# Reordered start-up activation loads, and the S5 input turn-around spread over two ticks and two engines

A Trainium2 kernel in Tile, reviewed for correctness before it was run.

## The reference

~~~python
import math
import jax, jax.numpy as jnp
from jax import lax
import numpy as np
D_MODEL = 2048
BATCH = 1
SEQ = 256
DEPTH = 1
CHUNK = 64
S5_WIDTH = 1024
S5_GROUP_WIDTH = 16
S5_GROUPS = S5_WIDTH // S5_GROUP_WIDTH
S5_STATE = 64
SGU_WIDTH = 1024
SGU_HEADS = 8
SGU_HEAD_DIM = SGU_WIDTH // SGU_HEADS
MLP_CHUNK = 128
MIX_IN = S5_WIDTH + 2 * SGU_WIDTH
D_FF = 5632
NORM_EPS = 1e-6
DT_MIN = 1e-3
DT_MAX = 1e-1
kernel_name = 'hybrid_s5_sgu_macaron_block'
def rms_norm(x, g):
    xf = x.astype(jnp.float32)
    y = xf * lax.rsqrt(jnp.mean(xf * xf, axis=-1, keepdims=True) + NORM_EPS)
    return (y * g.astype(jnp.float32)).astype(x.dtype)
def layer_norm(x, g, b):
    xf = x.astype(jnp.float32)
    mu = jnp.mean(xf, axis=-1, keepdims=True)
    var = jnp.mean(jnp.square(xf - mu), axis=-1, keepdims=True)
    y = (xf - mu) * lax.rsqrt(var + NORM_EPS)
    return (y * g.astype(jnp.float32) + b.astype(jnp.float32)).astype(x.dtype)
def swiglu_ffn(h, w_gate, w_up, w_down):
    return (jax.nn.silu(h @ w_gate) * (h @ w_up)) @ w_down
def _complex_affine_combine(e1, e2):
    a1r, a1i, b1r, b1i = e1
    a2r, a2i, b2r, b2i = e2
    ar = a2r * a1r - a2i * a1i
    ai = a2r * a1i + a2i * a1r
    br = a2r * b1r - a2i * b1i + b2r
    bi = a2r * b1i + a2i * b1r + b2i
    return (ar, ai, br, bi)
def s5_mixer(u, a_re, a_im, log_dt, b_re, b_im, c_re, c_im, d_skip, w_glu, b_glu):
    bsz, seq, _ = u.shape
    uf = u.astype(jnp.float32).reshape(bsz, seq, S5_GROUPS, S5_GROUP_WIDTH)
    lam_re = a_re.astype(jnp.float32)
    lam_im = a_im.astype(jnp.float32)
    dt = jnp.exp(log_dt.astype(jnp.float32))[:, None]
    decay = jnp.exp(lam_re * dt)
    abar_re = decay * jnp.cos(lam_im * dt)
    abar_im = decay * jnp.sin(lam_im * dt)
    denom = lam_re * lam_re + lam_im * lam_im
    num_re = abar_re - 1.0
    num_im = abar_im
    k_re = (num_re * lam_re + num_im * lam_im) / denom
    k_im = (num_im * lam_re - num_re * lam_im) / denom
    bu_re = jnp.einsum('blgc,gpc->blgp', uf, b_re.astype(jnp.float32))
    bu_im = jnp.einsum('blgc,gpc->blgp', uf, b_im.astype(jnp.float32))
    in_re = k_re * bu_re - k_im * bu_im
    in_im = k_re * bu_im + k_im * bu_re
    a_r = jnp.broadcast_to(abar_re, in_re.shape)
    a_i = jnp.broadcast_to(abar_im, in_re.shape)
    _, _, x_re, x_im = lax.associative_scan(
        _complex_affine_combine, (a_r, a_i, in_re, in_im), axis=1)
    y = (jnp.einsum('blgp,gcp->blgc', x_re, c_re.astype(jnp.float32))
         - jnp.einsum('blgp,gcp->blgc', x_im, c_im.astype(jnp.float32))
         + d_skip.astype(jnp.float32) * uf)
    y = jax.nn.gelu(y.reshape(bsz, seq, S5_WIDTH)).astype(u.dtype)
    return y * jax.nn.sigmoid(y @ w_glu + b_glu)
def sgu_mixer(uv, ln_g, ln_b, w_s, b_s):
    u, v = jnp.split(jax.nn.gelu(uv), 2, axis=-1)
    v = layer_norm(v, ln_g, ln_b)
    bsz, seq, _ = v.shape
    n_chunks = seq // MLP_CHUNK
    v = v.reshape(bsz, n_chunks, MLP_CHUNK, SGU_HEADS, SGU_HEAD_DIM)
    blk = jnp.arange(MLP_CHUNK) // CHUNK
    mask = blk[:, None] >= blk[None, :]
    ws = jnp.where(mask[None], w_s, jnp.zeros((), w_s.dtype))
    mixed = jnp.einsum('hts,bnshc->bnthc', ws, v) + jnp.transpose(b_s)[:, :, None]
    return u * mixed.reshape(bsz, seq, SGU_WIDTH)
def setup_inputs(seed: int = 0) -> dict:
    key = jax.random.key(seed)
    keys = iter(jax.random.split(key, 40))
    L = DEPTH
    D = D_MODEL
    def nrm(shape, scale):
        return scale * jax.random.normal(next(keys), shape, jnp.float32)
    x = nrm((BATCH, SEQ, D), 1.0)
    ffn1_norm = 1.0 + nrm((L, D), 0.02)
    ffn1_w_gate = nrm((L, D, D_FF), D ** -0.5)
    ffn1_w_up = nrm((L, D, D_FF), D ** -0.5)
    ffn1_w_down = nrm((L, D_FF, D), D_FF ** -0.5)
    mix_norm = 1.0 + nrm((L, D), 0.02)
    w_in = nrm((L, D, MIX_IN), D ** -0.5)
    n_idx = jnp.arange(S5_STATE, dtype=jnp.float32)
    s5_a_re = -0.5 + nrm((L, S5_GROUPS, S5_STATE), 0.01)
    s5_a_im = math.pi * n_idx + nrm((L, S5_GROUPS, S5_STATE), 0.01)
    s5_log_dt = math.log(DT_MIN) + jax.random.uniform(
        next(keys), (L, S5_GROUPS), jnp.float32) * (math.log(DT_MAX) - math.log(DT_MIN))
    s5_b_re = nrm((L, S5_GROUPS, S5_STATE, S5_GROUP_WIDTH), (2 * S5_GROUP_WIDTH) ** -0.5)
    s5_b_im = nrm((L, S5_GROUPS, S5_STATE, S5_GROUP_WIDTH), (2 * S5_GROUP_WIDTH) ** -0.5)
    s5_c_re = nrm((L, S5_GROUPS, S5_GROUP_WIDTH, S5_STATE), S5_STATE ** -0.5)
    s5_c_im = nrm((L, S5_GROUPS, S5_GROUP_WIDTH, S5_STATE), S5_STATE ** -0.5)
    s5_d = nrm((L, S5_GROUPS, S5_GROUP_WIDTH), 1.0)
    s5_w_glu = nrm((L, S5_WIDTH, S5_WIDTH), S5_WIDTH ** -0.5)
    s5_b_glu = nrm((L, S5_WIDTH), 0.01)
    sgu_ln_g = 1.0 + nrm((L, SGU_WIDTH), 0.02)
    sgu_ln_b = nrm((L, SGU_WIDTH), 0.01)
    sgu_w_s = nrm((L, SGU_HEADS, MLP_CHUNK, MLP_CHUNK), 0.05)
    sgu_b_s = 1.0 + nrm((L, SGU_HEADS, MLP_CHUNK), 0.05)
    w_branch_a = nrm((L, S5_WIDTH, D), S5_WIDTH ** -0.5)
    w_branch_b = nrm((L, SGU_WIDTH, D), SGU_WIDTH ** -0.5)
    w_gate = nrm((L, D, 2 * D), D ** -0.5)
    b_gate = nrm((L, 2 * D), 0.01)
    w_out = nrm((L, D, D), D ** -0.5)
    ffn2_norm = 1.0 + nrm((L, D), 0.02)
    ffn2_w_gate = nrm((L, D, D_FF), D ** -0.5)
    ffn2_w_up = nrm((L, D, D_FF), D ** -0.5)
    ffn2_w_down = nrm((L, D_FF, D), D_FF ** -0.5)
    final_norm = 1.0 + nrm((D,), 0.02)
    return {
        'x': x,
        'ffn1_norm': ffn1_norm, 'ffn1_w_gate': ffn1_w_gate, 'ffn1_w_up': ffn1_w_up,
        'ffn1_w_down': ffn1_w_down,
        'mix_norm': mix_norm, 'w_in': w_in,
        's5_a_re': s5_a_re, 's5_a_im': s5_a_im, 's5_log_dt': s5_log_dt,
        's5_b_re': s5_b_re, 's5_b_im': s5_b_im, 's5_c_re': s5_c_re, 's5_c_im': s5_c_im,
        's5_d': s5_d, 's5_w_glu': s5_w_glu, 's5_b_glu': s5_b_glu,
        'sgu_ln_g': sgu_ln_g, 'sgu_ln_b': sgu_ln_b, 'sgu_w_s': sgu_w_s, 'sgu_b_s': sgu_b_s,
        'w_branch_a': w_branch_a, 'w_branch_b': w_branch_b,
        'w_gate': w_gate, 'b_gate': b_gate, 'w_out': w_out,
        'ffn2_norm': ffn2_norm, 'ffn2_w_gate': ffn2_w_gate, 'ffn2_w_up': ffn2_w_up,
        'ffn2_w_down': ffn2_w_down,
        'final_norm': final_norm,
    }
def reference(x, ffn1_norm, ffn1_w_gate, ffn1_w_up, ffn1_w_down, mix_norm, w_in,
              s5_a_re, s5_a_im, s5_log_dt, s5_b_re, s5_b_im, s5_c_re, s5_c_im, s5_d,
              s5_w_glu, s5_b_glu, sgu_ln_g, sgu_ln_b, sgu_w_s, sgu_b_s,
              w_branch_a, w_branch_b, w_gate, b_gate, w_out,
              ffn2_norm, ffn2_w_gate, ffn2_w_up, ffn2_w_down, final_norm):
    for i in range(DEPTH):
        h = rms_norm(x, ffn1_norm[i])
        x = x + 0.5 * swiglu_ffn(h, ffn1_w_gate[i], ffn1_w_up[i], ffn1_w_down[i])
        h = rms_norm(x, mix_norm[i])
        proj = h @ w_in[i]
        u_a = proj[..., :S5_WIDTH]
        uv_b = proj[..., S5_WIDTH:]
        y_a = s5_mixer(u_a, s5_a_re[i], s5_a_im[i], s5_log_dt[i], s5_b_re[i], s5_b_im[i],
                       s5_c_re[i], s5_c_im[i], s5_d[i], s5_w_glu[i], s5_b_glu[i])
        y_b = sgu_mixer(uv_b, sgu_ln_g[i], sgu_ln_b[i], sgu_w_s[i], sgu_b_s[i])
        gates = jax.nn.sigmoid(h @ w_gate[i] + b_gate[i])
        g_a, g_b = jnp.split(gates, 2, axis=-1)
        merged = g_a * (y_a @ w_branch_a[i]) + g_b * (y_b @ w_branch_b[i])
        x = x + merged @ w_out[i]
        h = rms_norm(x, ffn2_norm[i])
        x = x + 0.5 * swiglu_ffn(h, ffn2_w_gate[i], ffn2_w_up[i], ffn2_w_down[i])
    return rms_norm(x, final_norm)
_drawn_inputs = setup_inputs
def setup_inputs(seed=0):
    import zlib
    import numpy as np
    out = dict(_drawn_inputs(seed))
    spreads = {}
    factors = {'ffn1_norm': 6.186,
     'mix_norm': 5.698,
     's5_a_re': 64.0,
     's5_a_im': 32.368,
     's5_log_dt': 32.952,
     's5_b_re': 45.488,
     's5_b_im': 45.824,
     's5_c_re': 44.76,
     's5_c_im': 44.928,
     's5_b_glu': 64.0,
     'sgu_ln_g': 35.248,
     'sgu_ln_b': 64.0,
     'sgu_b_s': 3.648,
     'b_gate': 37.985,
     'ffn2_norm': 21.521,
     'final_norm': 7.662}
    for name, (base, spread) in spreads.items():
        noise = np.random.default_rng([zlib.crc32(name.encode()), seed]).standard_normal(out[name].shape)
        drawn = base * np.exp(spread * noise) if base else spread * noise
        out[name] = __import__('jax').numpy.asarray(drawn.astype(out[name].dtype))
    for name, factor in factors.items():
        out[name] = (out[name] * factor).astype(out[name].dtype)
    return out
~~~

## The kernel before

This version passed the check below.

Parts that the change does not touch are left out, as marked.

~~~python
import math
from contextlib import ExitStack
import concourse.bass as bass
import concourse.tile as tile
from concourse import mybir
from concourse._compat import with_exitstack
from concourse.masks import make_identity
F32 = mybir.dt.float32
F32R = mybir.dt.float32r
BF16 = mybir.dt.bfloat16
AF = mybir.ActivationFunctionType
ALU = mybir.AluOpType
AX = mybir.AxisListType
PSUM = bass.MemoryType.PSUM
DRAM = bass.MemoryType.DRAM
P = 128
D = 2048
T = 256
DFF = 5632
KD = D // P
KF = DFF // P
EPS = 1e-6
N = 512
SUB = 2048
LOOK = 2
NRAW = 3
NSPL = 3
GROUPS1 = (3, 4, 4)
GROUPS2 = (4, 4, 3)
MAGIC = 12582912.0
# ... lines 31 to 35 left out
PI_IN = 3.1415925
NPAIR = 32
GP = 8
NG = NPAIR // GP
HALF = (slice(0, 64), slice(64, 128))
WARM = 10
# ... lines 42 to 44 left out
def kernel_body(
    ctx: ExitStack,
    tc: tile.TileContext,
    xt: bass.AP,
    xk: bass.AP,
    vec: bass.AP,
# ... lines 51 to 74 left out
):
    nc = tc.nc
    act, dve, pe, pool = nc.scalar, nc.vector, nc.tensor, nc.gpsimd
    cst = ctx.enter_context(tc.tile_pool(name="cst", bufs=1))
    ev = ctx.enter_context(tc.tile_pool(name="ev", bufs=1))
    wp = ctx.enter_context(tc.tile_pool(name="wp", bufs=1))
    hp = ctx.enter_context(tc.tile_pool(name="hp", bufs=1))
    dr = ctx.enter_context(tc.tile_pool(name="dr", bufs=1, space=DRAM))
    ps = ctx.enter_context(tc.tile_pool(name="ps", bufs=3, space=PSUM))
    ms = ctx.enter_context(tc.tile_pool(name="ms", bufs=2, space=PSUM))
    ctx.enter_context(tc.manual_schedule())
    x_sb = cst.tile([P, 2, D], F32, name="x_sb")
    vec_sb = cst.tile([P, 56], F32, name="vec_sb")
    dsk_sb = cst.tile([P, NPAIR], F32, name="dsk_sb")
    ident = cst.tile([P, P], F32, name="ident")
    eps_t = cst.tile([P, 1], F32, name="eps_t")
    ssq = cst.tile([P, 2, 4], F32, name="ssq")
    rho4 = cst.tile([P, NPAIR], F32, name="rho4")
# ... lines 93 to 95 left out
    def add(w, a=0, n=None):
        chunks.extend(w[i] for i in range(a, w.shape[0] if n is None else a + n))
    def braided(w, a, n, jobs):
        for i in range(jobs):
# ... lines 100 to 102 left out
    def strands(n):
        return 2 if n == 4 else 3
    def add_ffn(wg, wu, wd, groups, first):
        j, d = 0, 0
        for n in groups:
            for _ in range(n):
# ... lines 109 to 111 left out
                elif j == 0:
# ... lines 113 to 115 left out
                    add(wu, 3, 1)
                else:
                    add(wg, 4 * i, 4)
                    add(wu, 4 * i, 4)
# ... lines 120 to 137 left out
    NSUB = len(chunks)
    raws, splits = {}, {}
    st = dict(load=0, split=0, sub=0, off=0, tick=0)
    def load_to(i):
        while st["load"] <= min(i, NSUB - 1):
            j = st["load"]
            t = wp.tile([P, SUB], F32, tag="raw", name="raw", bufs=NRAW)
            nc.sync.dma_start(out=t, in_=chunks[j])
            raws[j] = t
            st["load"] += 1
    def split_piece(hi, lo, r, s):
        act.activation(out=hi[:, s], in_=r[:, s], func=AF.Copy)
        dve.tensor_tensor(out=lo[:, s], in0=r[:, s], in1=f(hi[:, s]), op=ALU.subtract)
    def split_to(i, parts=1):
        while st["split"] <= min(i, NSUB - 1):
# ... lines 153 to 155 left out
            hi = wp.tile([P, SUB], F32R, tag="whi", name="whi", bufs=NSPL)
            lo = wp.tile([P, SUB], F32R, tag="wlo", name="wlo", bufs=NSPL)
# ... lines 158 to 165 left out
    credit = [0.0, 0.5]
    def at(delta, fn):
        hooks.setdefault(st["tick"] + delta, []).append(fn)
    def flush():
# ... lines 170 to 187 left out
            credit[0] = 0.0
        st["tick"] += 1
    def take(n):
        if st["off"] % N == 0:
            tick()
        hi, lo = splits[st["sub"]]
        a = st["off"]
        st["off"] += n
        if st["off"] == SUB:
            st["off"] = 0
            st["sub"] += 1
        return hi[:, a:a + n], lo[:, a:a + n]
    def drain():
        while fillers:
            for _ in fillers.pop(0):
                pass
    def new_acc():
        return ps.tile([P, 2, N], F32, tag="acc", name="acc")
    def step(acc, lhs, k, first, last):
        hi, lo = take(N)
        for h in range(2):
            t = slice(h * P, h * P + P)
            pe.matmul(acc[:, h, :], lhsT=lhs[:, k, 0, t], rhs=hi, start=first, stop=False)
            pe.matmul(acc[:, h, :], lhsT=lhs[:, k, 0, t], rhs=lo, start=False, stop=False)
            pe.matmul(acc[:, h, :], lhsT=lhs[:, k, 1, t], rhs=hi, start=False, stop=last)
    def job(lhs, kt, evac):
        acc = new_acc()
        for k in range(kt):
            step(acc, lhs, k, k == 0, k == kt - 1)
        pend.append(lambda: evac(acc))
    def braid(jobs, between=None):
        accs = [new_acc() for _ in jobs]
        for (lhs, kt, _), acc in zip(jobs, accs):
            for k in range(kt - 4):
                step(acc, lhs, k, k == 0, False)
        if between:
            between()
        for (lhs, kt, evac), acc in zip(jobs, accs):
            for k in range(kt - 4, kt):
                step(acc, lhs, k, False, k == kt - 1)
            pend.append(lambda evac=evac, acc=acc: evac(acc))
    def ws_pair(rhs, kt, evac):
        acc = new_acc()
        for u in range(2):
            a = acc[:, u, :T]
            for k in range(kt):
                hi, lo = take(P)
                pe.matmul(a, lhsT=hi, rhs=rhs[:, k, 0, :], start=k == 0, stop=False)
                pe.matmul(a, lhsT=hi, rhs=rhs[:, k, 1, :], start=False, stop=False)
                pe.matmul(a, lhsT=lo, rhs=rhs[:, k, 0, :], start=False, stop=k == kt - 1)
        pend.append(lambda: evac(acc))
    def tmp():
        return ev.tile([P, 2, N], F32, tag="t", name="t", bufs=2)
    def small():
        return ev.tile([P, 8], F32, tag="sm", name="sm", bufs=2)
    def split2(dst, src, c=slice(0, T)):
        act.activation(out=dst[:, :, 0, c], in_=src, func=AF.Copy)
        dve.tensor_tensor(out=dst[:, :, 1, c], in0=src, in1=f(dst[:, :, 0, c]), op=ALU.subtract)
    def split_gain(dst, src, g, k):
        act.activation(out=dst[:, 0], in_=src, func=AF.Copy, scale=g[:, k:k + 1])
        dve.scalar_tensor_tensor(out=dst[:, 1], in0=src, scalar=g[:, k:k + 1],
                                 in1=f(dst[:, 0]), op0=ALU.mult, op1=ALU.subtract)
    def turned(src, c0, put):
        for b in range(2):
            q = ms.tile([P, 2, T], F32, tag="ms", name="q")
            for i in range(2):
                for h in range(2):
                    c = c0 + (2 * b + i) * P
                    pe.transpose(q[:, i, h * P:h * P + P], src[:, h, c:c + P], ident)
            put(b, q)
    def half_tile(name):
        return ev.tile([P, N], F32, tag="half", name=name, bufs=2)
    def turned_dma(src, put, wait):
        tt = tmp()
        for h in range(2):
            dve.transpose(out=tt[:, h, :], in_=src[:, h, :])
        d = dr.tile([4, 32, 2, 4, P], F32, tag="turn", name="turn", bufs=2)
        dv = d.rearrange("b j h k (a i) -> a j (h k) b i", a=4)
        for a in range(4):
            pool.dma_start(out=dv[a], in_=tt[32 * a:32 * a + 32].rearrange("j h (k b i) -> j (h k) b i", k=4, b=4))
        w = []
        for h in range(2):
            w.append(half_tile("w").rearrange("p (k t) -> p k t", k=4))
            pool.dma_start(out=w[h].rearrange("p k t -> p (k t)"),
                           in_=d[:, :, h].rearrange("b j k t -> (b j) (k t)"))
        at(wait, lambda: put(w))
    def split_turned(dst):
        def put(w):
            for h in range(2):
                split2(dst, w[h], slice(h * P, h * P + P))
        return put
    def rsqrt(dst, q, n, scratch):
        act.activation(out=dst, in_=q, func=AF.Sqrt, scale=1.0 / n, bias=eps_t)
        dve.reciprocal(dst, dst)
        dve.scalar_tensor_tensor(out=scratch, in0=q, scalar=EPS * n, in1=dst,
                                 op0=ALU.add, op1=ALU.mult)
        dve.scalar_tensor_tensor(out=scratch, in0=scratch, scalar=-0.5 / n, in1=dst,
                                 op0=ALU.mult, op1=ALU.mult)
        dve.scalar_tensor_tensor(out=dst, in0=scratch, scalar=1.5, in1=dst,
                                 op0=ALU.add, op1=ALU.mult)
    def square(m, h):
        j = ev.tile([P, N], BF16, tag="junk", name="junk", bufs=1)
        act.activation(out=j, in_=x_sb[:, h, m * N:m * N + N], func=AF.Square,
                       accum_out=ssq[:, h, m:m + 1])
    def rms(hs=slice(0, 2)):
        r = ev.tile([P, 2], F32, tag="rc", name="rc", bufs=2)[:, hs]
        s = small()
        n = hs.stop - hs.start
        dve.tensor_reduce(out=s[:, 0:n], in_=ssq[:, hs, :], axis=AX.X, op=ALU.add)
        rsqrt(r, s[:, 0:n], D, s[:, 2:2 + n])
        return r
    norm = {}
    def new_norm():
        norm["r"] = rms()
    def rc(h):
        return norm["r"][:, h:h + 1]
    def add_residual(acc, m, scale):
        xs = x_sb[:, :, m * N:m * N + N]
        dve.scalar_tensor_tensor(out=xs, in0=acc, scalar=scale, in1=xs, op0=ALU.mult, op1=ALU.add)
    def residual(hT, g, scale):
        def make(m):
            def put(w):
                for i in range(4):
                    k = 4 * m + i
                    for h in range(2):
                        split_gain(hT[:, k, :, h * P:h * P + P], w[h][:, i], g, k)
            def evac(acc):
                add_residual(acc, m, scale)
                for h in range(2):
                    square(m, h)
                turned_dma(x_sb[:, :, m * N:m * N + N], put, 18)
                if m == 3:
                    at(4, new_norm)
            return evac
        return make
    def ffn(hT, gp, groups, last_down, begin=None, rates=None):
        state = {}
        def gate_evac(acc):
            s = tmp()
            for h in range(2):
                act.activation(out=s[:, h, :], in_=acc[:, h, :], func=AF.Silu, scale=rc(h))
            state["g"] = s
        def up_evac(gt, j, n):
            def evac(acc):
                s = state["g"]
                for h in range(2):
                    dve.scalar_tensor_tensor(out=s[:, h, :], in0=acc[:, h, :], scalar=rc(h), in1=s[:, h, :],
                                             op0=ALU.mult, op1=ALU.mult)
                turned_dma(s, split_turned(gt[:, 4 * j:4 * j + 4]), 24 if j < n - 1 else 17)
            return evac
        def down(m):
            return lambda acc: add_residual(acc, m, 0.5)
        for i, n in enumerate(groups):
            gt = gp.tile([P, 16, 2, T], F32R, tag="gt", name="gt")
            if rates:
                credit[1] = rates[i]
            for j in range(n):
                if i == 0 and j == 0:
                    if begin is not None:
                        begin(gate_evac, up_evac(gt, j, n))
                    else:
                        braid([(hT, KD, gate_evac), (hT, KD, up_evac(gt, j, n))])
                    continue
                job(hT, KD, gate_evac)
                job(hT, KD, up_evac(gt, j, n))
            if i == len(groups) - 1:
                last_down(gt, 4 * n)
            else:
                downs(gt, 4 * n, [down(m) for m in range(4)])
    def downs(gt, kt, evacs):
# ... lines 358 to 361 left out
    stash_e = dr.tile([2, 2, 4, NPAIR, 64], F32, name="stash_e")
    stash_v = dr.tile([NG, P, 2 * GP * 64], F32, name="stash_v")
    stash_c = dr.tile([NG, P, 2 * GP * 80], F32, name="stash_c")
    stash_g = dr.tile([NG, 16, 2 * GP * 64], F32, name="stash_g")
    stash_t = dr.tile([NG, P, GP * 64], F32, name="stash_t")
    stash_w = dr.tile([NG, P, 2 * GP * 64], F32, name="stash_w")
    u_dr = dr.tile([P, 4, 8, 64], F32, name="u_dr")
    y_dr = dr.tile([P, 4, 8, 64], F32, name="y_dr")
    def s5_prepare():
        pa = tc.alloc_tile_pool(name="pa", bufs=1)
        en = pa.tile([P, 2, 1, NPAIR], F32, name="en")
        an = pa.tile([P, 2, 5, NPAIR], F32, name="an")
        wn = pa.tile([P, 2, 6, NPAIR], F32, name="wn")
        em = pa.tile([64, 2, 4, 64], F32, name="em")
        am = pa.tile([64, 2, 4, 64], F32, name="am")
        pq = tc.alloc_tile_pool(name="pq", bufs=1)
        lc = pq.tile([P, 3, NPAIR], F32, name="lc")
        lm = pq.tile([64, 3, 64], F32, name="lm")
        pool.dma_start(out=lc, in_=s5l)
        pool.dma_start(out=lm, in_=s5m)
        pc = pq.tile([P, 14, NPAIR], F32, name="pc")
        pm = pq.tile([64, 14, 64], F32, name="pm")
        wc = pq.tile([P, NPAIR], F32R, name="wc")
        wm = pq.tile([64, 64], F32R, name="wm")
        L = [dict(r=pc, l=lc, e=en, a=an, w=wc), dict(r=pm, l=lm, e=em, a=am, w=wm)]
        def tt_(o, a, b, op):
            dve.tensor_tensor(out=o, in0=a, in1=b, op=op)
        def arg(x, v):
            return x if isinstance(x, (int, float)) else x(v)
        def R(i):
            return lambda v: v["r"][:, i, :]
# ... lines 393 to 401 left out
        def ts2(o, a, s1, s2, op0, op1):
            for v in L:
                if s2 is None:
                    dve.tensor_scalar(out=o(v), in0=a(v), scalar1=s1, scalar2=None, op0=op0)
                else:
                    dve.tensor_scalar(out=o(v), in0=a(v), scalar1=s1, scalar2=s2, op0=op0, op1=op1)
        def stt2(o, a, s1, b, op0, op1):
            for v in L:
                dve.scalar_tensor_tensor(out=o(v), in0=a(v), scalar=s1, in1=b(v), op0=op0, op1=op1)
        def act2(o, a, fn, scale=1.0):
            for v in L:
                act.activation(out=o(v), in_=a(v), func=fn, scale=scale)
        def cmul2(o, a, b, vs=L):
            s = [R(9), R(10), R(11), R(12)]
# ... lines 416 to 421 left out
        def exp2(dst, x, r, n):
            W = lambda v: v["w"]
# ... lines 424 to 429 left out
            act2(W, n, AF.Exp, math.log(2.0))
            ts2(dst, r, 1.0 / 5040.0, None, ALU.mult, None)
            for c in (720.0, 120.0, 24.0, 6.0, 2.0, 1.0):
                stt2(dst, dst, 1.0 / c, r, ALU.add, ALU.mult)
            yield
            stt2(dst, dst, 1.0, lambda v: f(v["w"]), ALU.add, ALU.mult)
        yield
        are, aim, ldt = Lm(0), Lm(1), Lm(2)
# ... lines 438 to 498 left out
        pb = tc.alloc_tile_pool(name="pb", bufs=1)
        def scratch(n, *dims):
            t = pb.tile([P, GP * 80], F32, tag=f"m{n}", name=f"m{n}")
# ... lines 502 to 506 left out
        def product(o_re, o_im, sh, w, b, conj):
# ... lines 508 to 516 left out
            if conj:
                dve.scalar_tensor_tensor(out=o_im, in0=m[0], scalar=-1.0, in1=m[1],
                                         op0=ALU.mult, op1=ALU.subtract)
            else:
                tt_(o_im, m[0], m[1], ALU.add)
            yield
        se = stash_e.rearrange("i l s q p -> i (l s) (q p)")
        def load_par(g):
            t = pb.tile([P, 4, GP, 16], F32, tag="par", name="par", bufs=2)
            pool.dma_start(out=t, in_=s5bc[:, :, g * GP:(g + 1) * GP, :])
            return t
        for g in range(NG):
            gw = slice(g * GP * 64, (g + 1) * GP * 64)
            eb = pb.tile([P, 2, GP * 64], F32, tag="p0", name="eb")
            for i in range(2):
                pool.dma_start(out=eb[:, i, :], in_=se[i, :, gw].unsqueeze(1).to_broadcast([8, 16, GP * 64]))
            bt = pb.tile([P, 2, GP * 64], F32, tag="p1", name="bt")
# ... lines 534 to 539 left out
            vt = pb.tile([P, 2, GP * 64], F32, tag="p2", name="vt")
# ... lines 541 to 546 left out
        for g in range(NG):
# ... lines 548 to 552 left out
            ca = pb.tile([P, 2, GP, 5, 16], F32, tag="ca", name="ca")
# ... lines 554 to 558 left out
            bb = pb.tile([P, 2, GP, 16], F32, tag="bb", name="bb")
            yield from product(bb[:, 0], bb[:, 1], sb, lambda i: en[:, i, 0, gs].unsqueeze(2).to_broadcast(sb),
                               lambda i: par[:, i], False)
            cas = pb.tile([P, GP, 2, 64], F32, tag="p1", name="cas")
            bbs = pb.tile([P, GP, 2, 16], F32, tag="bbs", name="bbs")
            for i in range(2):
                for h in range(2):
                    q = slice(64 * h, 64 * h + 64)
                    o = slice(64 * i, 64 * i + 64)
                    act.activation(out=cas[o, :, h, :], in_=ca[q, i, :, 0:4, :].rearrange("p q s c -> p q (s c)"),
                                   func=AF.Copy)
                    act.activation(out=bbs[o, :, h, :], in_=bb[q, i], func=AF.Copy)
                yield
            gsb = pb.tile([16, 2 * GP, 64], F32, tag="p2", name="gsb")
            for b in range(2):
                q = ms.tile([P, 512], F32, tag="ms", name="q")
# ... lines 575 to 579 left out
                yield
                act.activation(out=gsb[:, 8 * b:8 * b + 8, :].rearrange("p q x -> p (q x)"), in_=q[0:16, :],
                               func=AF.Copy)
            pool.dma_start(out=stash_g[g], in_=gsb.rearrange("p q x -> p (q x)"))
            tt = pb.tile([P, GP, 64], F32, tag="tt", name="tt")
# ... lines 585 to 592 left out
        for g in range(NG):
            gs = slice(g * GP, (g + 1) * GP)
            tab = pb.tile([P, 2, GP, 64], F32, tag="p0", name="tab")
# ... lines 596 to 615 left out
    def s5_mix(sp, u_all):
        def load_v(g):
            t = sp.tile([P, 2, GP, 64], F32, tag="vt", name="vt")
# ... lines 619 to 622 left out
        def load_u(g):
            t = sp.tile([P, GP, 64], F32, tag="u4", name="u4", bufs=2)
# ... lines 625 to 630 left out
        yT = boxes["yT"] = mxb.tile([P, 4, 8, 64], F32, tag="uy", name="yT")
        xs = sp.tile([P, 2, GP, 65], F32, name="xs")
# ... lines 633 to 636 left out
        def load_tab(g):
            t = sp.tile([P, 2, GP, 64], F32, tag="tab", name="tab")
            pool.dma_start(out=t.rearrange("p i q j -> p (i q j)"), in_=stash_w[g])
            d = sp.tile([P, GP, 64], F32, tag="d4", name="d4")
            act.activation(out=d, in_=rho4[:, g * GP:(g + 1) * GP].unsqueeze(2).to_broadcast([P, GP, 64]),
                           func=AF.Copy)
            pool.memset(d[:, :, 0:1], 0.0)
            return t, d
        def load_cm(g):
            t = sp.tile([P, GP, 64], F32, tag="tm", name="tmat")
            pool.dma_start(out=t.rearrange("p q c -> p (q c)"), in_=stash_t[g])
            c = sp.tile([P, 2 * GP * 80], F32, tag="cm", name="cm")
# ... lines 649 to 654 left out
        for g in range(NG):
            gs = slice(g * GP, (g + 1) * GP)
            vv = []
            for i in range(2):
                q = ms.tile([P, 512], F32, tag="ms", name="q")
# ... lines 660 to 668 left out
            mt = [sp.tile([P, GP, 64], F32, tag=f"r{i}", name=f"r{i}") for i in range(4)]
# ... lines 670 to 683 left out
            o_(mt[2], mt[0], co, ALU.mult)
            o_(mt[3], mt[1], si, ALU.mult)
            yield
            o_(xs[:, 0, :, 1:65], mt[2], mt[3], ALU.subtract)
            o_(mt[2], mt[0], si, ALU.mult)
            yield
            o_(mt[3], mt[1], co, ALU.mult)
            o_(xs[:, 1, :, 1:65], mt[2], mt[3], ALU.add)
            if g + 1 < NG:
                tab, d4 = load_tab(g + 1)
            yield
            yield
            yield
            yield
            q = ms.tile([P, 512], F32, tag="ms", name="q")
            for j in range(GP):
                o = slice(j * 64, j * 64 + 64)
                for h in HALF:
                    pe.matmul(q[h, o], lhsT=tmat[h, j, :], rhs=u4[h, j, :], start=True, stop=False)
                for i in range(2):
                    for h in HALF:
                        pe.matmul(q[h, o], lhsT=cm[h, i, j, 16:80], rhs=xs[h, i, j, 0:64],
                                  start=False, stop=(i == 1))
                if j == GP // 2 - 1:
                    yield
            if g + 1 < NG:
                tmat, cm = load_cm(g + 1)
            yield
            y = sp.tile([P, GP, 64], F32, tag="r0", name="y")
            o_(y, u4, dsk_sb[:, gs].unsqueeze(2).to_broadcast([P, GP, 64]), ALU.mult)
            if g + 1 < NG:
                u4 = u4n
            o_(y, q.rearrange("p (q j) -> p q j", j=64), y, ALU.add)
            act.activation(out=y, in_=y, func=AF.Gelu_apprx_tanh)
            for l in range(2):
                pool.dma_start(out=yv[g, l], in_=y[64 * l:64 * l + 64].rearrange("p q j -> p (q j)"))
            pool.dma_start(out=yT[32 * g:32 * g + 32].rearrange("p s k j -> p (s k j)"),
                           in_=y_dr[32 * g:32 * g + 32].rearrange("p s k j -> p (s k j)"))
            yield
        yield
        yield
        yield
    pool.memset(eps_t, EPS)
    make_identity(nc, ident)
    warm = ms.tile([P, 512], F32, tag="ms", name="warm")
    for i in range(WARM):
        pe.matmul(warm[:, :P], lhsT=ident, rhs=ident, start=True, stop=True)
    hd = tc.alloc_tile_pool(name="hd", bufs=1)
    xT = hd.tile([P, KD, T], F32, name="xT")
    act.dma_start(out=vec_sb, in_=vec)
    nc.sync.dma_start(out=xT[:, 0:1, :], in_=xt[:, 0:1, :])
    act.activation(out=ssq[:, 0, 0:1], in_=eps_t, func=AF.Silu)
    r0 = wp.tile([P, SUB], F32, tag="raw", name="raw", bufs=NRAW)
    pieces = [slice(i * N, (i + 1) * N) for i in range(4)]
    for i, s in enumerate(pieces):
        nc.sync.dma_start(out=r0[:, s], in_=chunks[0][:, s])
        if i == 0:
            nc.sync.dma_start(out=xT[:, 1:2, :], in_=xt[:, 1:2, :])
    st["load"] = 1
    for i in range(1, 3):
        nc.sync.dma_start(out=xT[:, 2 * i:2 * i + 2, :], in_=xt[:, 2 * i:2 * i + 2, :])
        load_to(i)
    nc.sync.dma_start(out=xT[:, 6:10, :], in_=xt[:, 6:10, :])
    nc.sync.dma_start(out=xT[:, 10:16, :], in_=xt[:, 10:16, :])
    pool.dma_start(out=dsk_sb, in_=s5d)
    h1 = hp.tile([P, KD, 2, T], F32R, tag="h", name="h1")
    def split_h1(k0):
        for k in (k0, k0 + 1):
            split_gain(h1[:, k], xT[:, k, :], g1, k)
    def begin(ev_g, ev_u):
        acc_g, acc_u = new_acc(), new_acc()
        for k in range(KD):
            for acc in (acc_g, acc_u):
                step(acc, h1, k, k == 0, k == KD - 1)
        pend.append(lambda: ev_g(acc_g))
        pend.append(lambda: ev_u(acc_u))
    hi0 = wp.tile([P, SUB], F32R, tag="whi", name="whi", bufs=NSPL)
    lo0 = wp.tile([P, SUB], F32R, tag="wlo", name="wlo", bufs=NSPL)
    for i, s in enumerate(pieces):
        if i < 2:
            split_gain(h1[:, i], xT[:, i, :], g1, i)
        split_piece(hi0, lo0, r0, s)
    splits[0] = (hi0, lo0)
    st["split"] = 1
    split_h1(2)
    split_to(1, 4)
    split_h1(4)
    split_to(2, 2)
    for i in range(5):
        at(2 + 3 * i, lambda i=i: split_h1(2 * i + 6))
    def first_norm():
        for h in range(2):
            for m in range(4):
                square(m, h)
        new_norm()
        hd.release()
    at(8, lambda: nc.sync.dma_start(out=x_sb, in_=xk))
    at(24, first_norm)
    gp = tc.alloc_tile_pool(name="gp", bufs=1, side="right")
    at(26, lambda: fillers.append(s5_prepare()))
    box2 = {}
    def down_mix(gt, kt):
        drain()
        credit[1] = 0.5
        h2 = box2["h"] = hp.tile([P, KD, 2, T], F32R, tag="h", name="h2")
        mk = residual(h2, g2, 0.5)
        downs(gt, kt, [mk(m) for m in range(4)])
    ffn(h1, gp, GROUPS1, down_mix, begin, (0.3, 0.35, 0.35))
    gp.release()
    h2 = box2["h"]
    mxa = tc.alloc_tile_pool(name="mxa", bufs=1)
    mb = mxa.tile([P, 2, D], F32, name="mb")
    ybT = mxa.tile([P, 8, 2, T], F32R, tag="yb_ga", name="ybT")
    mxb = tc.alloc_tile_pool(name="mxb", bufs=1)
    u_all = mxb.tile([P, 4, 8, 64], F32, tag="uy", name="u_all")
    sg = tc.alloc_tile_pool(name="sg", bufs=1)
    ws_sb = sg.tile([P, 8, P], F32, name="ws_sb")
    bs_sb = sg.tile([P, 8], F32, name="bs_sb")
    v = sg.tile([P, 2, 1024], F32, name="v")
    ub = sg.tile([P, 2, 1024], F32, name="ub")
    pool.dma_start(out=ws_sb, in_=wst)
    pool.dma_start(out=bs_sb, in_=bst)
    pool.memset(ws_sb[64:128, :, 0:64], 0.0)
    def gelu_to(dst, n):
        def evac(acc):
            for h in range(2):
                act.activation(out=dst[:, h, n * N:n * N + N], in_=acc[:, h, :],
                               func=AF.Gelu_apprx_tanh, scale=rc(h))
        return evac
    def load_bias(i):
        b = half_tile("bias")
        act.dma_start(out=b, in_=bgr[i:i + 1, :].to_broadcast([P, N]))
        return b
    def layer_norm():
        lng = [load_bias(8), load_bias(10)]
        yield
        stt = sg.tile([P, 2, 2, 6], F32, name="stt")
        mv = sg.tile([P, 2, 2], F32, name="mv")
        rs = sg.tile([P, 2], F32, name="rs")
        nm = sg.tile([P, 2], F32, name="nm")
        for h in range(2):
            for c in range(2):
                dve.bn_stats(out=stt[:, h, c, :], in_=v[:, h, c * 512:c * 512 + 512])
            dve.bn_aggr(out=mv[:, h, :], in_=stt[:, h].rearrange("p c s -> p (c s)"))
        yield
        rsqrt(rs, mv[:, :, 1], 1, small()[:, 0:2])
        for h in range(2):
            dve.scalar_tensor_tensor(out=nm[:, h:h + 1], in0=mv[:, h, 0:1], scalar=-1.0,
                                     in1=rs[:, h:h + 1], op0=ALU.mult, op1=ALU.mult)
            act.activation(out=v[:, h, :], in_=v[:, h, :], func=AF.Identity,
                           scale=rs[:, h:h + 1], bias=nm[:, h:h + 1])
            yield
        for c in range(2):
            s = slice(c * N, c * N + N)
            for b, op in ((lng[2 * c], ALU.mult), (lng[2 * c + 1], ALU.add)):
                for h in range(2):
                    dve.tensor_tensor(out=v[:, h, s], in0=v[:, h, s], in1=b, op=op)
                if c == 0:
                    lng.append(load_bias(9 if op == ALU.mult else 11))
                yield
        yield
    def sgu():
        for c in range(2):
            for n in range(2):
                q = ms.tile([P, 4, P], F32, tag="ms", name="q")
                for i in range(4):
                    hd_ = 4 * c + i
                    pe.matmul(q[:, i, :], lhsT=ws_sb[:, hd_, :], rhs=v[:, n, hd_ * P:hd_ * P + P],
                              start=True, stop=True)
                yield
                for i in range(4):
                    hd_ = 4 * c + i
                    u = ub[:, n, hd_ * P:hd_ * P + P]
                    dve.scalar_tensor_tensor(out=u, in0=q[:, i, :], scalar=bs_sb[:, hd_:hd_ + 1], in1=u,
                                             op0=ALU.add, op1=ALU.mult)
            yield
            yield
            yield
            yield
            turned(ub, c * N, lambda b, q, c=c: split2(ybT[:, 4 * c + 2 * b:4 * c + 2 * b + 2], q))
            yield
    braid([(h2, KD, gelu_to(v, 0)), (h2, KD, gelu_to(v, 1))])
    pend.append(lambda: fillers.append(layer_norm()))
    job(h2, KD, gelu_to(ub, 0))
    job(h2, KD, gelu_to(ub, 1))
    pend.append(lambda: fillers.append(sgu()))
    def ua_evac(n):
        def put(b, q):
            m = 2 * n + b
            for i in range(2):
                k = 2 * m + i
                dve.tensor_copy(u_all[:, :, k, :].rearrange("p s j -> p j s"),
                                q[:, i].rearrange("p (j s) -> p j s", s=4))
            pool.dma_start(out=u_dr[:, :, 2 * m:2 * m + 2].rearrange("p s k j -> p s (k j)"),
                           in_=u_all[:, :, 2 * m:2 * m + 2].rearrange("p s k j -> p s (k j)"))
        def evac(acc):
            t = tmp()
            for h in range(2):
                act.activation(out=t[:, h, :], in_=acc[:, h, :], func=AF.Copy, scale=rc(h))
            at(1, lambda: turned(t, 0, put))
        return evac
    boxes = {}
    def start_s5():
        drain()
        sg.release()
        sp = tc.alloc_tile_pool(name="sp", bufs=1)
        boxes["sp"] = sp
        credit[1] = 0.68
        fillers.append(s5_mix(sp, u_all))
    job(h2, KD, ua_evac(0))
    job(h2, KD, ua_evac(1))
    pend.append(lambda: at(2, start_s5))
    biases = {}
    border = [4, 5, 6, 7, 0, 1, 2, 3]
    def next_bias(i):
        p = border.index(i) + 1
        if p < 8:
            biases[border[p]] = load_bias(border[p])
    at(1, lambda: biases.update({4: load_bias(4)}))
    def gate(acc, i, dst):
        t = tmp()
        b = biases.pop(i)
        next_bias(i)
        for h in range(2):
            dve.scalar_tensor_tensor(out=t[:, h, :], in0=acc[:, h, :], scalar=rc(h), in1=b,
                                     op0=ALU.mult, op1=ALU.add)
        act.activation(out=dst, in_=t, func=AF.Sigmoid)
    def cols(t, n):
        return t[:, :, n * N:n * N + N]
    def gb_evac(n):
        return lambda acc: gate(acc, 4 + n, cols(mb, n))
    def bb_evac(n):
        def evac(acc):
            dve.tensor_tensor(out=cols(mb, n), in0=acc, in1=cols(mb, n), op=ALU.mult)
        return evac
    for n in range(4):
        job(h2, KD, gb_evac(n))
        job(ybT, 8, bb_evac(n))
    def ga_evac(n):
        def evac(acc):
            if "ga" not in boxes:
                boxes["ga"] = mxa.tile([P, 2, D], F32, tag="yb_ga", name="ga")
            gate(acc, n, cols(boxes["ga"], n))
        return evac
    def split_y():
        drain()
        boxes["sp"].release()
        mxy = boxes["mxy"] = tc.alloc_tile_pool(name="mxy", bufs=1)
        ysp = boxes["ysp"] = mxy.tile([P, 8, 2, T], F32R, name="ysp")
        for k in range(8):
            src = boxes["yT"][:, :, k, :].rearrange("p s j -> p j s")
            d = [ysp[:, k, i].rearrange("p (j s) -> p j s", s=4) for i in range(2)]
            act.activation(out=d[0], in_=src, func=AF.Copy)
            dve.tensor_tensor(out=d[1], in0=src, in1=f(d[0]), op=ALU.subtract)
    for n in range(3):
        if n == 2:
            at(8, split_y)
        job(h2, KD, ga_evac(n))
    mxy, ysp, yT = boxes["mxy"], boxes["ysp"], boxes["yT"]
    mxr = tc.alloc_tile_pool(name="mxr", bufs=1, side="right")
    yas = mxr.tile([P, 8, 2, T], F32R, name="yas")
    def glu_evac(m):
        def evac(acc):
            t = tmp().rearrange("p a b -> p (a b)")[:, :2 * T].rearrange("p (a b) -> p a b", a=2)
            for i in range(2):
                act.activation(out=t[:, i, :], in_=acc[:, i, :T], func=AF.Sigmoid,
                               bias=bglu[:, 2 * m + i:2 * m + i + 1])
            for i in range(2):
# ... lines 952 to 962 left out
    mT = hp.tile([P, KD, 2, T], F32R, tag="h", name="mT")
# ... lines 964 to 976 left out
    def open_h3():
        mxr.release()
        mxa.release()
        later["p"] = tc.alloc_tile_pool(name="h3p", bufs=1)
        later["h3"] = later["p"].tile([P, KD, 2, T], F32R, name="h3")
# ... lines 982 to 986 left out
    gp2 = tc.alloc_tile_pool(name="gp2", bufs=1)
    def down_out(gt, kt):
        fin = hp.tile([P, 3, D], F32, tag="h", name="fin")
# ... lines 990 to 994 left out
        def evac(m):
            def go(acc):
# ... lines 997 to 1001 left out
                if m == 2:
                    act.activation(out=small()[:, 0:1], in_=eps_t, func=AF.Sqrt)
            return go
        braid([(gt, kt, evac(m)) for m in range(3)])
# ... lines 1006 to 1011 left out
        for h in range(2):
# ... lines 1013 to 1022 left out
            r = rms(slice(h, h + 1))
            for i, eng in enumerate((dve, act, dve, act)):
                o = xg[:, h, i * N:(i + 1) * N]
                if eng is dve:
                    dve.tensor_scalar(out=o, in0=o, scalar1=r, scalar2=None, op0=ALU.mult)
                    nc.sync.dma_start(out=out[:, h, i * N:(i + 1) * N], in_=o)
                else:
                    act.activation(out=o, in_=o, func=AF.Copy, scale=r)
                    act.dma_start(out=out[:, h, i * N:(i + 1) * N], in_=o)
    ffn(h3, gp2, GROUPS2, down_out)
    gp2.release()
    h3p.release()
_INS = ['xt', 'xk', 'vec', 'gf', 'bgr', 'w1s', 'w1g', 'w1u', 'w1d', 'w_in', 'wst', 'bst', 's5l', 's5m', 's5bt',
        's5bc', 's5d', 'w_glu', 'w_ba', 'w_bb', 'w_ga', 'w_gb', 'w_out', 'w2g', 'w2u', 'w2d']
def _layout(inputs):
    import numpy as np
    def wide(w):
        k, n = w.shape
        return w.reshape(k // 512, 4, P, n // N, N).transpose(3, 0, 2, 1, 4).reshape(-1, P, SUB)
    def blocks(w):
        k, n = w.shape
        b = w.reshape(k // P, P, n // P, P).transpose(2, 0, 1, 3).reshape(-1, SUB // P, P, P)
# ... lines 1045 to 1069 left out
    return {
        'xt': i['x'][0].T.reshape(KD, P, T).transpose(1, 0, 2),
        'xk': i['x'][0].reshape(2, P, D).transpose(1, 0, 2),
        'vec': np.concatenate([cols(i['ffn1_norm'][0]), cols(i['mix_norm'][0]), cols(i['ffn2_norm'][0]),
# ... lines 1074 to 1083 left out
        's5d': dsk,
        'w_glu': blocks(i['s5_w_glu'][0]), 'w_ba': wide(i['w_branch_a'][0]), 'w_bb': wide(i['w_branch_b'][0]),
        'w_ga': wide(i['w_gate'][0][:, :D]), 'w_gb': wide(i['w_gate'][0][:, D:]),
        'w_out': wide(i['w_out'][0]),
        'w2g': wide(i['ffn2_w_gate'][0]), 'w2u': wide(i['ffn2_w_up'][0]), 'w2d': down(i['ffn2_w_down'][0], GROUPS2),
    }
def kernel(**inputs):
# ... lines 1091 to 1098 left out
    for name in _INS:
        a = _np.ascontiguousarray(laid[name])
        arrays[f"in_{name}_dram"] = a
        args.append(nc.dram_tensor(f"in_{name}_dram", a.shape, _mybir.dt.from_np(a.dtype), kind="ExternalInput").ap())
    args.append(nc.dram_tensor("out_0_dram", (P, 2, D), F32, kind="ExternalOutput").ap())
# ... lines 1104 to 1109 left out
~~~

## The change

The change smooths two places where the matmul stream is held up. At start-up, the later slices of `xT` are queued behind the weight loads that are needed sooner. In the S5 input path, the two transpose blocks of each `ua` job are issued three ticks apart. The copies out of PSUM are also divided between the Vector and Scalar engines, so that neither engine takes the whole burst.

~~~diff
--- before.py
+++ after.py
@@ -246,10 +246,10 @@
     def split_gain(dst, src, g, k):
         act.activation(out=dst[:, 0], in_=src, func=AF.Copy, scale=g[:, k:k + 1])
         dve.scalar_tensor_tensor(out=dst[:, 1], in0=src, scalar=g[:, k:k + 1],
                                  in1=f(dst[:, 0]), op0=ALU.mult, op1=ALU.subtract)
-    def turned(src, c0, put):
-        for b in range(2):
+    def turned(src, c0, put, blocks=(0, 1)):
+        for b in blocks:
             q = ms.tile([P, 2, T], F32, tag="ms", name="q")
             for i in range(2):
                 for h in range(2):
                     c = c0 + (2 * b + i) * P
@@ -742,10 +742,8 @@
     st["load"] = 1
     for i in range(1, 3):
         nc.sync.dma_start(out=xT[:, 2 * i:2 * i + 2, :], in_=xt[:, 2 * i:2 * i + 2, :])
         load_to(i)
-    nc.sync.dma_start(out=xT[:, 6:10, :], in_=xt[:, 6:10, :])
-    nc.sync.dma_start(out=xT[:, 10:16, :], in_=xt[:, 10:16, :])
     pool.dma_start(out=dsk_sb, in_=s5d)
     h1 = hp.tile([P, KD, 2, T], F32R, tag="h", name="h1")
     def split_h1(k0):
         for k in (k0, k0 + 1):
@@ -766,10 +764,12 @@
     splits[0] = (hi0, lo0)
     st["split"] = 1
     split_h1(2)
     split_to(1, 4)
+    nc.sync.dma_start(out=xT[:, 6:10, :], in_=xt[:, 6:10, :])
     split_h1(4)
     split_to(2, 2)
+    nc.sync.dma_start(out=xT[:, 10:16, :], in_=xt[:, 10:16, :])
     for i in range(5):
         at(2 + 3 * i, lambda i=i: split_h1(2 * i + 6))
     def first_norm():
         for h in range(2):
@@ -871,17 +871,22 @@
         def put(b, q):
             m = 2 * n + b
             for i in range(2):
                 k = 2 * m + i
-                dve.tensor_copy(u_all[:, :, k, :].rearrange("p s j -> p j s"),
-                                q[:, i].rearrange("p (j s) -> p j s", s=4))
+                dst = u_all[:, :, k, :].rearrange("p s j -> p j s")
+                src = q[:, i].rearrange("p (j s) -> p j s", s=4)
+                if i == 0:
+                    dve.tensor_copy(dst, src)
+                else:
+                    act.activation(out=dst, in_=src, func=AF.Copy)
             pool.dma_start(out=u_dr[:, :, 2 * m:2 * m + 2].rearrange("p s k j -> p s (k j)"),
                            in_=u_all[:, :, 2 * m:2 * m + 2].rearrange("p s k j -> p s (k j)"))
         def evac(acc):
             t = tmp()
             for h in range(2):
                 act.activation(out=t[:, h, :], in_=acc[:, h, :], func=AF.Copy, scale=rc(h))
-            at(1, lambda: turned(t, 0, put))
+            for b in range(2):
+                at(1 + 3 * b, lambda b=b: turned(t, 0, put, (b,)))
         return evac
     boxes = {}
     def start_s5():
         drain()
~~~

## The check

The check is the build for the chip, then a run in the instruction-level simulator with its race detector on. The run must end, and the outputs must be finite and agree with the reference within bounds. The ways it can end:

A. it passes
B. a data race: two accesses to the same memory (SBUF, PSUM or DRAM) that nothing orders, a PSUM bank conflict among them
C. a semaphore race: a wait that different increments can meet, or an increment or clear that is not ordered with a wait and can change what the wait sees
D. deadlock or hang: instructions wait on each other for ever, whether the build finds the cycle, the simulator stops, or the run times out
E. NaN or inf turns up in an output or on the way
F. wrong values: finite, but they differ from the reference by more than the check allows
G. a read of memory that was never written or still holds another tile's data, or an access out of bounds
H. the build refuses the kernel: no space, an operand or instruction that the hardware rules do not allow, or a check of the builder such as low-precision accumulation
I. the chip stops the program with an error

## The review, before the run

The place that deserves the least trust is the new hook `at(1 + 3 * b, lambda b=b: turned(t, 0, put, (b,)))`, set against the unchanged `pend.append(lambda: at(2, start_s5))`.

**Order of writing and reading `u_dr`.**
- Let T0 be the tick at which the second `ua` evacuation is flushed. The entry behind it in `pend` registers `start_s5`, most naturally in the same flush.
- Before the change, both blocks ran at T0+1, so `u_dr` was fully written in program order before `start_s5` at T0+2.
- Now block 0 (m=2, k=4,5) runs at T0+1 and block 1 (m=3, k=6,7) runs at T0+4. `start_s5` stays at T0+2 and appends `s5_mix` to the fillers with `credit[1] = 0.68`.
- From zero credit, the filler reaches 0.68 at T0+2 and 1.36 at T0+3. Its first step therefore runs at T0+3, or at T0+2 if credit was left over. Both come before T0+4.

**What that first step reads.**
- `load_u(g)` fills `u4`, `[P, GP, 64]`, and its DMA lines are not shown.
- The layout of `yT[32 * g:32 * g + 32]`, taken over all k, implies that group g needs 32 channels of every k from 0 to 7. `load_u(0)` would then include k=6,7.
- The natural place for `load_u(0)` is the set-up before `for g in range(NG)`, with no yield in front of it.
- The load is then traced before the write of `u_dr[:, :, 6:8]`. Tile derives dependencies from trace order, so it would only make the later write wait for the read. It cannot supply data that has not been written.
- `u_dr` is its own DRAM tile and those bytes have no earlier writer. The read fetches never-written memory, and, if nothing stops the read itself, the simulator's NaN fill would go into `u4` and the S5 matmuls.
- Two hidden details could rescue it: a yield before `load_u(0)`, with hooks run before fillers in `tick`, or a flush that spaces its entries. Neither is visible.

**PSUM in `put`.**
- `q` is `[P, 2, T]` fp32, 2 KiB, exactly one bank. DVE now reads `q[:, 0]` and ACT reads `q[:, 1]`.
- The Trainium skill's PSUM page says that ScalarE and VectorE reads in one bank and quadrant collide even at disjoint columns.
- Tile serializes same-bank pairs of two engines within a tensor, so this should cost a wait and not be a fault. ACT waiting for DVE here makes no cycle.

**`u_all`.**
- The two engines write disjoint k slices, and the `u_dr` DMA reads both and waits for both.
- `yT` shares tag `uy`, but its first write is at the end of group 0, after T0+4. The slot hand-over is sound.

**`t` and `ms` slots.** Tag `t` has two buffers. The next `tmp()` comes with the following job's evacuation, about 16 ticks later, so `t` outlives T0+4. `ms` has two banks and stays safe.

**Activation access pattern.** `dst` with order `p j s` has only free-dimension strides, and `split_y` already gives ACT a pattern of that kind. The dtypes are fp32 throughout.

**Start-up loads.**
- `split_h1(4)` reads `xT[:, 4:6]`, loaded in the `range(1, 3)` loop.
- The first reader of `xT[:, 6:]` is the hook at tick 2. Both moved DMAs are traced before `ffn` starts the ticks. `split_h1(10)` at tick 8 and `split_h1(14)` at tick 14 also follow.
- On the sync queue the moved loads may sit behind raw-tile loads waiting for splits of chunks 0 and 1. Those splits need only `xT[:, 0:4]` ahead of them on ACT and DVE, so no cycle forms.

**`turned` default.** `blocks=(0, 1)` leaves the `sgu` call unchanged, and `m = 2 * n + b` still receives the right b.

**Numerics.** ACT Copy of fp32 replaces a DVE copy of the same data. No tolerance is at stake.

Chances: A 23%, B 5%, C 1%, D 4%, E 25%, F 3%, G 37%, H 1%, I 1%.

Forecast: G

## The result

The version produced NaN or inf.

~~~text
NonfiniteError: u_dr_90 has 8192 nan elements, 25%
~~~

## The repair

A later version passed the same check. Against the failing version:

~~~diff
--- before.py
+++ after.py
@@ -879,19 +879,19 @@
                 else:
                     act.activation(out=dst, in_=src, func=AF.Copy)
             pool.dma_start(out=u_dr[:, :, 2 * m:2 * m + 2].rearrange("p s k j -> p s (k j)"),
                            in_=u_all[:, :, 2 * m:2 * m + 2].rearrange("p s k j -> p s (k j)"))
         def evac(acc):
             t = tmp()
             for h in range(2):
                 act.activation(out=t[:, h, :], in_=acc[:, h, :], func=AF.Copy, scale=rc(h))
             for b in range(2):
-                at(1 + 3 * b, lambda b=b: turned(t, 0, put, (b,)))
+                at(1 + (3 - 2 * n) * b, lambda b=b: turned(t, 0, put, (b,)))
         return evac
     boxes = {}
     def start_s5():
         drain()
         sg.release()
         sp = tc.alloc_tile_pool(name="sp", bufs=1)
         boxes["sp"] = sp
         credit[1] = 0.68
         fillers.append(s5_mix(sp, u_all))
~~~

## Why

The fault is the new hook `at(1 + 3 * b, lambda b=b: turned(t, 0, put, (b,)))`, together with the unchanged `pend.append(lambda: at(2, start_s5))`. The change moved the last write of `u_dr` to a later tick than the hook that releases its reader.

`ua_evac(n)` handles two blocks, with `m = 2 * n + b`. Block m writes `u_dr[:, :, 2 * m:2 * m + 2]`, so the four blocks cover k = 0 to 7, two at a time. In the last evacuation n is 1. Its blocks are m = 2 (k = 4, 5) and m = 3 (k = 6, 7).

Let T0 be the tick at which that evacuation is flushed.

- Before the change, both blocks ran from one hook at T0+1. The entry that starts the S5 stage stands behind the evacuation in `pend`, and it adds a further delay of 2. All of `u_dr` was therefore written, in program order, before `s5_mix` could begin.
- After the change, block 0 runs at T0+1 and block 1 at T0+4. If both `pend` entries are flushed in one tick, `start_s5` runs at T0+2 and appends `s5_mix(sp, u_all)` to the fillers. A step of that generator then comes before T0+4.

Tile derives dependencies from the order in which instructions are traced. A read traced before the write gets no wait for it, and the later write is only made to wait for the read. No other printed line writes k = 6 and 7 of `u_dr`, so the load reads DRAM that still holds the simulator's NaN fill.

The numbers in `NonfiniteError: u_dr_90 has 8192 nan elements, 25%` fit this. If 8192 is 25%, the access covers 32768 elements. The whole tile has 128 * 4 * 8 * 64 = 262144, so the message counts one access and not the tile. Half of a `u4` tile is 64 * 8 * 64 = 32768 elements, the same size as the `yv[g, l]` store of 64 partitions. A missing block is 2 of 8 values of k, which is 25%. Exactly one of the four blocks was unwritten. The n = 0 blocks ran a whole job of KD = 16 steps earlier, so the missing one is m = 3.

The repair is one line: `at(1 + (3 - 2 * n) * b, ...)`. For n = 0 the blocks stay at +1 and +4, which is harmless because another job follows. For n = 1 they are at +1 and +2. The last write hook is now registered before `start_s5`, for the same tick at the latest. `hooks.setdefault(..., []).append(fn)` keeps the order of registration. If the omitted hook loop runs the list in that order, as the pass suggests, the write is traced before `s5_mix` is even appended to the fillers, and Tile gives the load a true dependency on it.

This cures the fault and does not merely silence the check. The ordering still rests on tick constants.

The other edits are unrelated. The moved `xT` loads, the `blocks` parameter and the split of the PSUM copies between DVE and ACT all remain in the version that passes.

The evidence does not settle the exact tick of the early load, because the bodies of `flush`, `tick` and `load_u` are left out. It also does not show whether loads for later groups were early as well.

## On a chip

Yes, it would do harm: the load would take whatever bytes DRAM held at k = 6 and 7, and the S5 branch would compute from them, giving wrong outputs with no error or possibly NaN. This rests on the code and the tool message, which together show a read traced before the only printed write of those bytes. It was not run on a chip.

## The review in hindsight

The review found the cause. It set the `1 + 3 * b` hook against the unchanged `at(2, start_s5)`, placed block 1 at T0+4 and the first filler step at T0+2 or T0+3, and named k=6,7 of `u_dr` as the bytes read too soon.

It chose the letter G where the result is E. Its own sentence, "the simulator's NaN fill would go into `u4` and the S5 matmuls", already pointed to E. `u_dr` is a tile of its own with no earlier tenant, so no refusal over an earlier tile's bytes could apply. A never-written byte in it shows up as NaN when it is read. The wording of G also names never-written memory, so the cause alone fits both letters; what favours E is the printed `NonfiniteError`: the simulator fills such memory with NaN.

The review could also have worked out the share: one block of four missing is 2 of 8 values of k, or 25% of the load. The points it closed on PSUM, the `t` and `ms` slots and the start-up loads are consistent with the pass of the repaired version, which keeps that code except for the tick of the last block.

## What to carry to other kernels

When a producer's work is spread over later hooks or ticks, recompute the time of its last piece and compare it with the hook that releases the consumer. A delay that was sufficient for the old burst is not adjusted by itself.

Under Tile, a read traced before its write gets no dependency on that write, so program order across deferred callbacks has to be right by hand. Look hardest at the last trip: here the same delay was harmless for n = 0 and fatal for n = 1.
